# A change to a kernel

A Trainium2 kernel in Tile. Each change is traced through the code before it is run; then its result is given, and at the end why.

## The inputs

From the reference program:

~~~python
D_MODEL = 1024
BATCH = 1
SEQ = 1024
DEPTH = 1
ROPE_THETA = 10000.0
NORM_EPS = 1e-6
Q_BLOCK = 128
DIFF_HEADS = 4
DIFF_HEAD_DIM = 64
DIFF_V_DIM = 2 * DIFF_HEAD_DIM
DIFF_WIDTH = DIFF_HEADS * DIFF_V_DIM
DIFF_QK_COLS = DIFF_HEADS * 2 * DIFF_HEAD_DIM
MLA_HEADS = 4
MLA_NOPE = 128
MLA_ROPE = 64
MLA_V = 128
MLA_Q_RANK = 384
MLA_KV_RANK = 256
MLA_WIDTH = MLA_HEADS * MLA_V
SPLIT_SIZES = (DIFF_QK_COLS, DIFF_QK_COLS, DIFF_WIDTH, DIFF_WIDTH,
               MLA_Q_RANK, MLA_KV_RANK, MLA_ROPE, MLA_WIDTH,
               D_MODEL, D_MODEL)
IN_COLS = sum(SPLIT_SIZES)
kernel_name = "hybrid_diffattn_mla_gated_block"
_drawn_inputs = setup_inputs
def setup_inputs(seed: int = 0) -> dict:
    key = jax.random.key(seed)
    ks = jax.random.split(key, 20)
    L = DEPTH
    nrm = lambda k, shape, fan: jax.random.normal(k, shape, jnp.float32) * fan ** -0.5
    gain = lambda k, n: 1.0 + 0.05 * jax.random.normal(k, (L, n), jnp.float32)
    x = jax.random.normal(ks[0], (BATCH, SEQ, D_MODEL), jnp.float32)
    positions = jnp.broadcast_to(jnp.arange(SEQ, dtype=jnp.int32), (BATCH, SEQ))
    return {
        "x": x,
        "positions": positions,
        "norm_in": gain(ks[1], D_MODEL),
        "w_in": nrm(ks[2], (L, D_MODEL, IN_COLS), D_MODEL),
        "diff_lambda_q1": 0.1 * jax.random.normal(ks[3], (L, DIFF_HEAD_DIM), jnp.float32),
        "diff_lambda_k1": 0.1 * jax.random.normal(ks[4], (L, DIFF_HEAD_DIM), jnp.float32),
        "diff_lambda_q2": 0.1 * jax.random.normal(ks[5], (L, DIFF_HEAD_DIM), jnp.float32),
        "diff_lambda_k2": 0.1 * jax.random.normal(ks[6], (L, DIFF_HEAD_DIM), jnp.float32),
        "diff_subln": gain(ks[7], DIFF_V_DIM),
        "mla_q_norm": gain(ks[8], MLA_Q_RANK),
        "w_uq": nrm(ks[9], (L, MLA_Q_RANK, MLA_HEADS * (MLA_NOPE + MLA_ROPE)), MLA_Q_RANK),
        "mla_kv_norm": gain(ks[10], MLA_KV_RANK),
        "w_ukv": nrm(ks[11], (L, MLA_KV_RANK, MLA_HEADS * (MLA_NOPE + MLA_V)), MLA_KV_RANK),
        "w_proj_diff": nrm(ks[12], (L, DIFF_WIDTH, D_MODEL), DIFF_WIDTH),
        "w_proj_mla": nrm(ks[13], (L, MLA_WIDTH, D_MODEL), MLA_WIDTH),
        "w_out": nrm(ks[14], (L, D_MODEL, D_MODEL), D_MODEL),
        "norm_final": 1.0 + 0.05 * jax.random.normal(ks[15], (D_MODEL,), jnp.float32),
    }
def setup_inputs(seed=0):
    import zlib
    import numpy as np
    out = dict(_drawn_inputs(seed))
    spreads = {}
    factors = {'diff_lambda_q1': 8.0,
     'diff_lambda_k1': 5.994,
     'diff_lambda_q2': 64.0,
     'diff_lambda_k2': 2.751,
     'diff_subln': 12.041,
     'mla_q_norm': 8.0,
     'mla_kv_norm': 8.0}
    for name, (base, spread) in spreads.items():
        noise = np.random.default_rng([zlib.crc32(name.encode()), seed]).standard_normal(out[name].shape)
        drawn = base * np.exp(spread * noise) if base else spread * noise
        out[name] = __import__('jax').numpy.asarray(drawn.astype(out[name].dtype))
    for name, factor in factors.items():
        out[name] = (out[name] * factor).astype(out[name].dtype)
    return out
~~~

## The kernel

This version passes the check below. Parts that the changes do not touch are left out, as marked.

~~~python
import heapq
from collections import deque
import numpy as np
import concourse.bass as bass
import concourse.tile as tile
from concourse import mybir
F32 = mybir.dt.float32
F32R = mybir.dt.float32r
BF16 = mybir.dt.bfloat16
I32 = mybir.dt.int32
AF = mybir.ActivationFunctionType
ALU = mybir.AluOpType
PSUM = bass.MemoryType.PSUM
DRAM = bass.MemoryType.DRAM
P = 128
S = 1024
D = 1024
KD = D // P
NB = S // P
EPS = 1e-6
LAMBDA_INIT = 0.2
DIFF_SCALE = 64 ** -0.5
MLA_SCALE = 192 ** -0.5
MASKED = -1.0e30
ROW = 1 / 2.4
BIG = 3.0e38
MAGIC = float(np.float32(12582912.0))
TWO_PI = 2.0 * np.pi
# ... lines 29 to 31 left out
COARSE = 2048.0
PI_IN = 3.1415925
SWAP = [i ^ 1 for i in range(32)]
def f32(t):
    return t.bitcast(F32)
def emit(tc, a):
    nc = tc.nc
    V, A, G, T = nc.vector, nc.scalar, nc.gpsimd, nc.tensor
    def pool(name, side=None, space=None, bufs=1):
        kw = {}
        if side:
            kw["side"] = side
        if space is not None:
            kw["space"] = space
        return tc.alloc_tile_pool(name=name, bufs=bufs, reuse_waits="tile", **kw) if space is not DRAM \
            else tc.alloc_tile_pool(name=name, bufs=bufs, **kw)
    counter = [0]
    def nm(s):
        counter[0] += 1
        return f"{s}_{counter[0]}"
    def mk(p, shape, dt, tag, bufs=None):
        return p.tile(shape, dt, name=nm(tag), tag=tag, bufs=bufs)
    def one(p, shape, dt, name):
        return p.tile(shape, dt, name=name, tag=name, bufs=1)
# ... lines 56 to 58 left out
    def tick(ns):
        clock[0] += ns
        while later and clock[0] >= later[0][0]:
            heapq.heappop(later)[2]()
    def defer(ns, fn):
        counter[0] += 1
        heapq.heappush(later, (clock[0] + ns, counter[0], fn))
# ... lines 66 to 80 left out
    def drain():
        while queue or hook:
            fill(1.0)
    def flush():
        while later:
            heapq.heappop(later)[2]()
    def drive(gen):
        for gap in gen:
            fill(gap)
# ... lines 90 to 104 left out
    meanw = one(const, [P, 2], F32, "meanw")
    nhalf = one(const, [P, NB], F32, "nhalf")
    halfpi = one(const, [P, 1], F32, "halfpi")
    rstd = one(const, [P, NB], F32, "rstd")
    gsub = one(const, [P, 1], F32, "gsub")
    nlam = one(const, [P, 1], F32, "nlam")
    mask = one(const, [P, S], BF16, "mask")
    def rsqrt_mean(dst, ssq, n, w):
        V.tensor_scalar(ssq, ssq, 1.0 / n, EPS, op0=ALU.mult, op1=ALU.add)
        G.tensor_tensor(dst, ssq, nhalf[:, 0:w], op=ALU.pow)
    def split(hi, lo, src, eng=None):
        A.copy(hi, src)
        (eng or V).tensor_tensor(lo, src, f32(hi), op=ALU.subtract)
    def split_gain(hi, lo, src, gain):
        A.activation(hi, src, AF.Identity, scale=gain, bias=0.0)
        V.scalar_tensor_tensor(lo, src, gain, f32(hi), op0=ALU.mult, op1=ALU.subtract)
    def mm3(ps, lh, ll, rh, rl, first, last, skip=False):
        T.matmul(ps, lhsT=lh, rhs=rh, start=first, stop=False, skip_group_check=skip)
        T.matmul(ps, lhsT=lh, rhs=rl, start=False, stop=False, skip_group_check=skip)
        T.matmul(ps, lhsT=ll, rhs=rh, start=False, stop=last, skip_group_check=skip)
    def half(n):
        return slice(n * 512, n * 512 + 512)
    def blk(b):
        return slice(b * P, b * P + P)
    d_dv = [one(dram, [4, P, NB - 1, P], F32, f"d_dv{i}") for i in range(2)]
    d_df = one(dram, [4, P, 2, P], F32, "d_df")
    d_dr = one(dram, [NB, P, 512], F32, "d_dr")
    d_c = [one(dram, [6, P, S], F32, f"d_c{i}") for i in range(2)]
    d_cr = one(dram, [5, P, S], F32, "d_cr")
    d_qk = [one(dram, [4, P, S], F32, f"d_qk{h}") for h in range(4)]
    d_dg = one(dram, [4, P, S], F32, "d_dg")
    d_mv = [one(dram, [4, P, NB - 1, P], F32, f"d_mv{i}") for i in range(2)]
    d_mf = one(dram, [4, P, 2, P], F32, "d_mf")
    d_rope = one(dram, [2, P, S], F32, "d_rope")
# ... lines 139 to 141 left out
    d_t = [one(dram, [8, P, S], F32, f"d_t{i}") for i in range(2)]
    chores = deque()
    def chore():
        if chores:
            chores.popleft()()
    pt0 = pool("pt0", "left")
    rbc = one(pt0, [P, S], F32, "rbc")
# ... lines 149 to 152 left out
    def tmp(dt=F32):
        return mk(pst, [P, 512], dt, "t", 4)
    def block(name, i):
        return tuple(mk(ht, [P, 512], F32R, f"{name}{x}{i}", 1) for x in "hl")
    for name in ("b11", "t2", "b21", "t3", "b12", "t4", "b22"):
        comb[name] = [block(name, i) for i in range(4)]
    comb["t1"] = [None] * 4
    p0 = pool("p0", "right")
    ps0 = pool("ps0", space=PSUM)
    psd = [mk(ps0, [P, 512], F32, "bank", 8) for _ in range(NB)]
    cold = tmp(BF16)
    G.memset(cold, 0.0)
    for _ in range(8):
        T.matmul(psd[NB - 1], lhsT=cold[:, 0:P], rhs=cold, start=True, stop=True)
    KORD = (0, 4, 1, 5, 2, 6, 3, 7)
    def load_x(k):
        wr = mk(pw, [P, 512], F32, "wr", 6)
        xt = mk(p0, [P, S], F32, "big", 6)
        if k == 0:
            nc.sync.dma_start(xt[:, 0:256], a["xT"][k][:, 0:256])
            nc.scalar.dma_start(wr, a["w_dv"][k])
            nc.sync.dma_start(vecs, a["vecs"])
            nc.sync.dma_start(xt[:, 256:S], a["xT"][k][:, 256:S])
        else:
            nc.sync.dma_start(wr, a["w_dv"][k])
            nc.sync.dma_start(xt, a["xT"][k])
        return wr, xt
# ... lines 180 to 187 left out
    def names(k):
        return ("b11", "b12") if k < 4 else ("b21", "b22")
# ... lines 190 to 205 left out
    def sums_of(i):
        x1, x2 = loaded[2 * i][1], loaded[2 * i + 1][1]
        h0, h1 = half(0), half(1)
        def scale(x, k):
            A.activation(x, x, AF.Identity, scale=g_in[k], bias=0.0)
        def sub(out, p, q):
            V.tensor_tensor(out, p, q, op=ALU.subtract)
        def put(name, src):
            hi, lo = comb[name][i]
            split(hi, lo, src, G)
        def put_t1():
            comb["t1"][i] = block("b12", i)
            put("t1", x1[:, h0])
        yield scale(x1, i)
        yield scale(x2, i + 4)
# ... lines 221 to 227 left out
        yield put_t1()
    ssq = one(p0, [P, NB], F32, "ssq")
    rows = {}
    def load_row(b):
        rows[b] = mk(p0, [P, S], F32, "big", 6)
        nc.sync.dma_start(rows[b], a["x"][b])
    def square_row(b):
        junk = mk(pst, [P, S], BF16, "u", 3)
        A.activation(junk, rows.pop(b), AF.Square, accum_out=ssq[:, b:b + 1])
    def steps_of(gen):
        def step():
            next(gen, None)
        return step
    def add_chores(gen, n):
        f = steps_of(gen)
        chores.extend([f] * n)
    J_DQ, J_DK, J_DG, J_MG, J_GD, J_GM, J_C = 0, 4, 8, 12, 16, 24, 32
    xy = [(J_GD + j, J_GM + j) for j in range(8)]
# ... lines 246 to 252 left out
    def load_w_raw(u, which):
        if u < len(plan):
            for i, hf in which:
                t = mk(pw, [P, 512], F32, "wr", 6)
                nc.sync.dma_start(t.rearrange("p (k c) -> p k c", k=4), a["w_t"][plan[u][i]][:, 4 * hf:4 * hf + 4])
                raw_w[u, i, hf] = t
    def weights():
        def out(rhs, src, eng):
            wh = mk(pw, [P, 512], F32R, "wh", 4)
            wl = mk(pw, [P, 512], F32R, "wl", 4)
            split(wh, wl, src, eng)
            ready.append((wh, wl, rhs))
        def new(p_, q, op, eng):
            t = mk(pw, [P, 512], F32, "ws", 3)
            eng.tensor_tensor(t, p_, q, op=op)
            return t
        for u in range(len(plan)):
            a11, a21, a22, a12 = (raw_w.pop((u, *x)) for x in ((0, 0), (1, 0), (1, 1), (0, 1)))
            load_w_raw(u + 1, ((0, 0), (1, 0)))
            yield out("b11", a11, V)
            s1 = new(a21, a22, ALU.add, G)
            s2 = new(s1, a11, ALU.subtract, V)
            yield out("t2", s2, G)
            yield out("b21", a12, G)
            s3 = new(a11, a21, ALU.subtract, G)
            load_w_raw(u + 1, ((1, 1), (0, 1)))
            yield out("t3", s3, G)
            yield out("t1", s1, G)
            yield out("t4", a22, G)
            s4 = new(a12, s2, ALU.subtract, V)
            yield out("b22", s4, V)
    weight_steps = weights()
    def all_chores():
        while chores:
            chore()
    split_x(0)
    split_x(1)
    for s, k in enumerate(KORD):
        if s + 2 < 8:
            split_x(s + 2)
        wh, wl = wd.pop(s)
        if s % 2 == 0:
            add_chores(sums_of(s // 2), 10)
        for b in range(NB):
            hi, lo = comb[names(k)[b // 4]][k % 4]
            mm3(psd[b], hi[:, blk(b % 4)], lo[:, blk(b % 4)], wh, wl, s == 0, s == KD - 1)
            chore()
            if s == KD - 1:
                raw = tmp()
                A.copy(raw, psd[b])
                nc.sync.dma_start(d_dr[b], raw)
        if s == 0:
            loaded.append(load_x(KORD[5]))
        if s == 1:
            all_chores()
            loaded.append(load_x(KORD[6]))
            loaded.append(load_x(KORD[7]))
            nc.sync.dma_start(rc, a["ropec"])
        if s == 3:
            all_chores()
            load_w_raw(0, ((0, 0), (1, 0), (1, 1), (0, 1)))
            for b in range(2):
                load_row(b)
        if s == 5:
            all_chores()
            chores.extend([lambda b=b: square_row(b) for b in range(2)])
            for b in range(2, 4):
                load_row(b)
        if s == 6:
            next(weight_steps)
            next(weight_steps)
        if s == 7:
            next(weight_steps)
            chores.extend([lambda b=b: square_row(b) for b in range(2, 4)])
            all_chores()
            for b in range(4, NB):
                load_row(b)
    lam = one(p0, [P, 4, 64], F32, "lam")
    nc.sync.dma_start(lam, a["lam"].broadcast_to([P, 4, 64]))
    ls = one(p0, [P, 4], F32, "ls")
    lj = one(p0, [P, 2, 64], F32, "lj")
    def lambdas():
        for i in range(2):
            V.tensor_tensor_reduce(lj[:, i], lam[:, 2 * i], lam[:, 2 * i + 1], scale=1.0, scalar=0.0,
                                   op0=ALU.mult, op1=ALU.add, accum_out=ls[:, i:i + 1])
        A.activation(ls[:, 2:4], ls[:, 0:2], AF.Exp)
        V.tensor_tensor(nlam, ls[:, 3:4], ls[:, 2:3], op=ALU.subtract)
        V.tensor_scalar(nlam, nlam, LAMBDA_INIT, None, op0=ALU.subtract)
        V.tensor_scalar(gsub, g_sub, (1.0 - LAMBDA_INIT) * 0.25, None, op0=ALU.mult)
    chores.extend([lambda b=b: square_row(b) for b in range(4, NB)])
    chores.append(lambdas)
    ps0.release()
    psB = pool("psB", space=PSUM)
    CB = 6
    held = [0]
    def c_tile():
        while held[0] >= CB:
            chore()
        held[0] += 1
        return mk(pst, [P, 512], F32, "c", CB)
    def drop():
        held[0] -= 1
    def bankB():
        return mk(psB, [P, 512], F32, "mm", 6)
    def product(bank, start):
        wh, wl, rhs = ready.popleft()
        for i in range(4):
            hi, lo = comb[rhs][i]
            mm3(bank, wh[:, blk(i)], wl[:, blk(i)], hi, lo, start and i == 0, i == 3, not start)
            tick(3 * 226.7)
            chore()
            if i == 1:
                next(weight_steps, None)
    def unit(sink1, sink2, put):
        ba = bankB()
        product(ba, True)
        s1 = mk(pst, [P, 512], F32, "u", 3)
        A.copy(s1, ba)
        bb = bankB()
        product(bb, True)
        u2 = mk(pst, [P, 512], F32, "u", 3)
        V.tensor_tensor(u2, bb, s1, op=ALU.add)
        product(ba, False)
        put(sink1(0, ba, False), True)
        bc = bankB()
        product(bc, True)
        u3 = mk(pst, [P, 512], F32, "u", 3)
        V.tensor_tensor(u3, bc, u2, op=ALU.add)
        bd = bankB()
        product(bd, True)
        c22 = c_tile()
        V.tensor_tensor(c22, bd, u3, op=ALU.add)
        put(sink2(1, c22, True), False)
        be = bankB()
        product(be, True)
        c21 = c_tile()
        V.tensor_tensor(c21, be, u3, op=ALU.add)
        put(sink2(0, c21, True), False)
        product(bd, False)
        c12 = c_tile()
        V.tensor_tensor(c12, bd, u2, op=ALU.add)
        put(sink1(1, c12, True), False)
    def put_chores(steps, at_once):
        if at_once:
            chores.extendleft(reversed(steps))
        else:
            chores.extend(steps)
    def gated(src, n, owned, by=1.0):
        box = {}
        def first():
            g = box["g"] = src if owned else c_tile()
            if by == 1.0:
                V.tensor_tensor(g, src, rbc[:, half(n)], op=ALU.mult)
            else:
                V.scalar_tensor_tensor(g, src, by, rbc[:, half(n)], op0=ALU.mult, op1=ALU.mult)
        return box, first
    def sink_gate(i, j):
        def sink(n, src, owned):
            box, first = gated(src, n, owned)
            def second():
                A.activation(box["g"], box["g"], AF.Tanh, scale=0.5)
                nc.sync.dma_start(d_t[i][j][:, half(n)], box["g"])
                drop()
            return [first, second]
        return sink
    def sink_silu(dst, by):
        def sink(n, src, owned):
            box, first = gated(src, n, owned, by)
            def second():
                u = box["u"] = tmp()
                A.activation(u, box["g"], AF.Tanh, scale=0.5 / by)
            def third():
                u, g = box["u"], box["g"]
                V.scalar_tensor_tensor(g, u, 1.0, g, op0=ALU.add, op1=ALU.mult)
                nc.sync.dma_start(dst[:, half(n)], g)
                drop()
            return [first, lambda: (second(), third())]
        return sink
    def rotated(src, n, owned, box):
        def r1():
            t = box["t"] = tmp()
            V.stream_shuffle(t, src, SWAP)
        def r2():
            g = box["g"] = src if owned else c_tile()
            V.tensor_tensor(g, src, crs[:, half(n)], op=ALU.mult)
        def r3():
            V.tensor_tensor(box["t"], box["t"], srs[:, half(n)], op=ALU.mult)
        def r4():
            V.tensor_tensor(box["g"], box["g"], box["t"], op=ALU.add)
        return [lambda: (r1(), r2()), lambda: (r3(), r4())]
    def store_split(src, hi_d, lo_d):
        hi = mk(pst2, [P, 512], F32R, "uh", 2)
        lo = mk(pst2, [P, 512], F32R, "ul", 2)
        split(hi, lo, src)
        nc.sync.dma_start(hi_d, f32(hi))
        nc.sync.dma_start(lo_d, f32(lo))
    def sink_rope(hi_d, lo_d):
        def sink(n, src, owned):
            box = {}
            def last():
                store_split(box["g"], hi_d[:, half(n)], lo_d[:, half(n)])
                drop()
            return rotated(src, n, owned, box) + [last]
        return sink
    def sink_kr(n, src, owned):
        box = {}
        def last():
            store_split(box["g"], d_c[0][5][:, half(n)], d_c[1][5][:, half(n)])
            drop()
        return rotated(src, n, owned, box) + [last]
    cst = mk(psB, [P, 5, NB, 2], F32, "cst", 1)
    left_c = [10]
    def sink_c(t):
        def sink(n, src, owned):
            box = {}
            def first():
# ... lines 469 to 475 left out
                def sums():
                    for j in range(4):
                        T.matmul(cst[:, t, 4 * n + j], lhsT=q[:, blk(j)], rhs=meanw, start=True, stop=True)
                    left_c[0] -= 1
                    if not left_c[0]:
                        defer(1000, latent_norm)
                defer(3000, sums)
            return [first]
        return sink
    def spread(f, n, use):
# ... lines 486 to 494 left out
        def finish():
            b = mk(psB, [P, 512], F32, "tp", 1)
            T.matmul(b, lhsT=onesr, rhs=dg[0], start=True, stop=False)
            T.matmul(b, lhsT=onesr, rhs=dg[1], start=False, stop=True)
            use(b)
        defer(9000, finish)
    def latent_norm():
        cs = mk(pst2, [P, 5, NB], F32, "cs", 1)
        V.tensor_copy(cs, cst[:, :, :, 0])
        r2 = mk(pst2, [P, NB], F32, "r2", 1)
        V.tensor_tensor(r2, rstd, rstd, op=ALU.mult)
        jobs = []
        for name, ts, n_c in (("q", (0, 1, 2), 384), ("k", (3, 4), 256)):
            m = mk(pst2, [P, NB], F32, "m" + name, 1)
            V.tensor_tensor(m, cs[:, ts[0]], cs[:, ts[1]], op=ALU.add)
            if len(ts) > 2:
                V.tensor_tensor(m, m, cs[:, ts[2]], op=ALU.add)
            V.tensor_tensor(m, m, r2, op=ALU.mult)
            V.tensor_scalar(m, m, float(P) / n_c, EPS, op0=ALU.mult, op1=ALU.add)
            f = mk(pst2, [P, NB], F32, "f" + name, 1)
            G.tensor_tensor(f, m, nhalf, op=ALU.pow)
            V.tensor_tensor(f, f, rstd, op=ALU.mult)
            jobs += [(f, ts, n) for n in range(2)]
        def job(k):
# ... lines 519 to 521 left out
            def use(b):
                tiles = []
                for t in ts:
                    r = c_tile()
                    nc.sync.dma_start(r, d_cr[t][:, half(n)])
                    tiles.append(r)
                def scaled(t, r):
                    V.scalar_tensor_tensor(r, r, (g_q + g_kv)[t], b, op0=ALU.mult, op1=ALU.mult)
                def stored(t, r):
                    store_split(r, *(d[t][:, half(n)] for d in d_c))
                    drop()
                def steps():
                    for t, r in zip(ts, tiles):
                        chores.append(lambda t=t, r=r: scaled(t, r))
                        chores.append(lambda t=t, r=r: stored(t, r))
                    chores.append(lambda: job(k + 1))
                defer(4000, steps)
            spread(f, n, use)
        job(0)
    def rope_half(n):
        ang, r, kk, k2 = [mk(pst2, [P, 512], F32, f"r{i}", 1) for i in range(4)]
        pos = k2.bitcast(I32)
        nc.sync.dma_start(pos, a["positions"][:, half(n)].broadcast_to([P, 512]))
        yield
        V.tensor_copy(r, pos)
        V.tensor_scalar(ang, r, invf, None, op0=ALU.mult)
        yield
        V.tensor_scalar(kk, ang, 1.0 / (TWO_PI * COARSE), MAGIC, op0=ALU.mult, op1=ALU.add)
        V.tensor_scalar(kk, kk, MAGIC, None, op0=ALU.subtract)
        yield
        V.scalar_tensor_tensor(ang, kk, -COARSE * TP1, ang, op0=ALU.mult, op1=ALU.add)
        yield
        V.scalar_tensor_tensor(r, kk, -COARSE * (TWO_PI - TP1), ang, op0=ALU.mult, op1=ALU.add)
        yield
        V.tensor_scalar(k2, r, 1.0 / TWO_PI, MAGIC, op0=ALU.mult, op1=ALU.add)
        V.tensor_scalar(k2, k2, MAGIC, None, op0=ALU.subtract)
        yield
        V.scalar_tensor_tensor(r, k2, -TP1, ang, op0=ALU.mult, op1=ALU.add)
        yield
        for c in (TP2, TP3):
            V.scalar_tensor_tensor(r, kk, -COARSE * c, r, op0=ALU.mult, op1=ALU.add)
            yield
            V.scalar_tensor_tensor(r, k2, -c, r, op0=ALU.mult, op1=ALU.add)
            yield
        V.tensor_scalar(r, r, PI_IN, -PI_IN, op0=ALU.min, op1=ALU.max)
        A.activation(ang, r, AF.Abs)
        yield
        A.activation(kk, ang, AF.Sin, scale=-1.0, bias=halfpi)
        A.activation(k2, r, AF.Sin, scale=sgn)
        yield
        nc.sync.dma_start(d_rope[0][:, half(n)], kk)
        nc.sync.dma_start(d_rope[1][:, half(n)], k2)
        V.tensor_tensor(crs[:, half(n)], kk, rbc[:, half(n)], op=ALU.mult)
        yield
        V.tensor_tensor(srs[:, half(n)], k2, rbc[:, half(n)], op=ALU.mult)
    def have_rbc(n):
        def use(b):
            A.copy(rbc[:, half(n)], b)
            if n == 0:
                spread(rstd, 1, have_rbc(1))
            add_chores(rope_half(n), 15)
        return use
    def dv_block(b):
        r = c_tile()
        nc.sync.dma_start(r, d_dr[b])
        def parts_():
            V.tensor_scalar(r, r, rstd[:, b:b + 1], None, op0=ALU.mult)
            if b % 4 == 3:
                nc.sync.dma_start(d_df[:, :, b // 4, :].rearrange("h p c -> p h c"), r.rearrange("p (h c) -> p h c", h=4))
            if b < NB - 1:
                hi = mk(pst2, [P, 512], F32R, "uh", 2)
                lo = mk(pst2, [P, 512], F32R, "ul", 2)
                split(hi, lo, r)
                for i, v in enumerate((hi, lo)):
                    nc.sync.dma_start(d_dv[i][:, :, b, :].rearrange("h p c -> p h c"),
                                      f32(v).rearrange("p (h c) -> p h c", h=4))
            drop()
        defer(4000, lambda: chores.append(parts_))
    sinks = {}
    for h in range(4):
        sinks[J_DQ + h] = sink_rope(d_qk[h][0], d_qk[h][1])
        sinks[J_DK + h] = sink_rope(d_qk[h][2], d_qk[h][3])
        sinks[J_DG + h] = sink_silu(d_dg[h], 1.0)
        sinks[J_MG + h] = sink_silu(d_mg[h], 0.25)
    for j in range(8):
        sinks[J_GD + j] = sink_gate(0, j)
        sinks[J_GM + j] = sink_gate(1, j)
    for t in range(5):
        sinks[J_C + t] = sink_c(t)
    sinks[J_C + 5] = sink_kr
    rest = []
    def put_rest(steps, at_once):
        steps[0]()
        rest.extend(steps[1:])
    for u, (j1, j2) in enumerate(plan[:-1]):
        unit(sinks[j1], sinks[j2], put_chores)
        if u == 0:
            all_chores()
            rsqrt_mean(rstd, ssq, D, NB)
            p0.release()
            pst2 = pool("pst2", "left")
            crs = one(pst2, [P, S], F32, "crs")
            srs = one(pst2, [P, S], F32, "srs")
            spread(rstd, 0, have_rbc(0))
        if u == 8:
            V.memset(mask, 0.0)
            G.affine_select(out=mask, in_=mask, pattern=[[-1, S]], compare_op=ALU.is_ge, fill=MASKED,
                            base=S - P, channel_multiplier=1)
        if u in (4, 6):
            chores.extend([lambda b=b: dv_block(b) for b in range(2 * u - 8, 2 * u - 4)])
    all_chores()
    flush()
    all_chores()
    pst2.release()
    unit(*(sinks[j] for j in plan[-1]), put_rest)
    pw.release()
    ht.release()
    psB.release()
    wk = pool("wk", "right")
    pM = pool("pM", "right")
    pD = pool("pD", "right")
    ps = pool("ps", space=PSUM)
    for tag, width, bufs in (("sc", S, 2), ("pv", 512, 1), ("mm", 512, 2), ("tp", 512, 1)):
        for _ in range(bufs):
            mk(ps, [P, width], F32, tag, bufs)
    def bank():
        return mk(ps, [P, 512], F32, "mm", 2)
    def chunks(W):
        if W == 640:
            return [(0, 384), (384, 256)]
        out, c = [], 0
        while c < W:
            n = min(512, max(256, W - c))
            out.append((c, n))
            c += n
        return out
    def scores_tile(W):
        sc = mk(ps, [P, S], F32, "sc", 2)
        return sc[:, P:S] if W == 640 else sc
    def softmax(sc, W, scale, dst, sm):
        mn = mk(wk, [P, 1], F32, "mn", 4)
        V.tensor_tensor_reduce(sc[:, 0:W], sc[:, 0:W], mask[:, S - W:S], scale=-scale, scalar=BIG,
                               op0=ALU.add, op1=ALU.min, accum_out=mn)
        A.activation(dst, sc[:, 0:W], AF.Exp, scale=-1.0, bias=mn, accum_out=sm)
    probs = {}
    def values(key, g, v_of, tp_of, gap):
        nk = 4 * g + 4
        pr = [probs.pop((*key, i)) for i in range(4 * g, 4 * g + 4)]
        parts = {}
        def turn(kb):
            qs = [j for j in range(4) if 4 * g + j >= kb]
            off = qs[0] * P
            tp = tp_of(kb)
            for j in qs:
                T.transpose(tp[:, blk(j)], pr[j][:, blk(kb)], ident)
            tick(len(qs) * 109)
            if kb == nk - 1:
                pl = parts[kb] = mk(wk, [P, P], F32, "plast", 1)
                A.copy(pl, tp[:, 384:512])
            else:
                ph = mk(wk, [P, 512], F32R, "ph", 2)
                pl = mk(wk, [P, 512], F32R, "pl", 2)
                split(ph[:, off:512], pl[:, off:512], tp[:, off:512])
                parts[kb] = ph[:, off:512], pl[:, off:512], off
        turn(0)
        yield gap
        ov = mk(ps, [P, 512], F32, "pv", 1)
        for kb in range(nk):
            if kb + 1 < nk:
                turn(kb + 1)
            if kb == nk - 1:
                T.matmul(ov[:, 384:512], lhsT=v_of(kb), rhs=parts.pop(kb), start=False, stop=True)
                tick(4 * P * ROW)
            else:
                vh, vl = v_of(kb)
                ph, pl, off = parts.pop(kb)
                mm3(ov[:, off:512], vh, vl, ph, pl, kb == 0, False)
                tick(3 * (512 - off) * ROW)
# ... lines 700 to 702 left out
    def tp_any(kb):
        rot[0] += 1
        return bank() if rot[0] % 3 else mk(ps, [P, 512], F32, "tp", 1)
    def mixed(main, other, n):
        for x in main:
            yield x
            for _ in range(n):
                y = next(other, None)
                if y is not None:
                    yield y
    stacks, dvs, dgate = {}, {}, {}
    def load_stacks(h):
        st, kh, kl = stacks[h] = [[mk(pD, [P, S], F32R, f"{x}{m}", 1) for m in range(2)] for x in ("qs", "kh", "kl")]
        src = d_qk[h]
        for m in range(2):
            own, other = slice(64 * m, 64 * m + 64), slice(64 - 64 * m, 128 - 64 * m)
            nc.sync.dma_start(f32(st[m][own]), src[0][own])
            nc.sync.dma_start(f32(st[m][other]), src[1][own])
            for t, s_ in ((kh, src[2]), (kl, src[3])):
                nc.sync.dma_start(f32(t[m][own]), s_[own])
                nc.sync.dma_start(f32(t[m][other]), s_[own])
    def load_dv(h):
        vh = mk(pD, [P, NB - 1, P], F32R, "dvh", 1)
        vl = mk(pD, [P, NB - 1, P], F32R, "dvl", 1)
        vf = mk(pD, [P, 2, P], F32, "dvf", 1)
        nc.sync.dma_start(f32(vh), d_dv[0][h])
        nc.sync.dma_start(f32(vl), d_dv[1][h])
        nc.sync.dma_start(vf, d_df[h])
        dvs[h] = vh, vl, vf
        for g in range(2):
            dgate[h, g] = mk(pD, [P, 512], F32, "du", 2)
            nc.sync.dma_start(dgate[h, g], d_dg[h][:, half(g)])
# ... lines 735 to 737 left out
    def diff_scores(h, i):
        st, kh, kl = stacks[h]
        W = (i + 1) * P
# ... lines 741 to 743 left out
        sm = sums[h, i // 4]
        ea = probs["d", h, i] = mk(wk, [P, W], F32, f"e{i}", 1)
        eb = mk(pD, [P, S], F32, "eb", 2)
        for m, e in enumerate((ea, eb)):
            sc = scores_tile(W)
            for c0, n in chunks(W):
# ... lines 750 to 753 left out
        def combine():
            r = mk(wk, [P, 1], F32, "rs", 8)
            V.reciprocal(r, sm[1][:, j:j + 1])
            V.tensor_scalar(r, r, sm[0][:, j:j + 1], nlam, op0=ALU.mult, op1=ALU.mult)
            if j == 3:
                V.scalar_tensor_tensor(ea, eb[:, 0:W], r, ea, op0=ALU.mult, op1=ALU.add)
            else:
                G.tensor_scalar(eb[:, 0:W], eb[:, 0:W], r, 0.0, op0=ALU.mult, op1=ALU.add)
                G.tensor_tensor(ea, ea, eb[:, 0:W], op=ALU.add)
        return 4 * sum(n * ROW + 13 for _, n in chunks(W)), combine
    def diff_group_scores(h, g):
        pend = None
        for i in range(4 * g, 4 * g + 4):
            cost, combine = diff_scores(h, i)
            if pend:
                pend()
            pend = combine
            yield cost
        pend()
        yield 0
    def diff_norm(h, g, ov):
# ... lines 775 to 781 left out
        def variance():
            vb = mk(ps, [P, 512], F32, "tp", 1)
            for j in range(4):
                T.matmul(vb[:, 2 * j:2 * j + 2], lhsT=sq[:, blk(j)], rhs=meanw, start=True, stop=True)
            V.tensor_tensor(es, vb[:, 0:8].rearrange("p (a b) -> p a b", b=2)[:, :, 0], es, op=ALU.add)
            rv = mk(pD, [P, 4], F32, "rv", 2)
            G.tensor_tensor(rv, es, nhalf[:, 0:4], op=ALU.pow)
            defer(2500, lambda: diag(rv))
        def diag(rv):
            rh = mk(pD, [P, 4], F32R, "rvh", 2)
            rl = mk(pD, [P, 4], F32R, "rvl", 2)
            V.tensor_copy(rh, rv)
            V.tensor_tensor(rl, rv, f32(rh), op=ALU.subtract)
            dg = [mk(pD, [P, 512], F32R, x, 1) for x in ("dgh", "dgl")]
            for x, t in zip((rh, rl), dg):
                G.tensor_tensor(t.rearrange("p (a b) -> p a b", b=P), ident.unsqueeze(1).broadcast_to([P, 4, P]),
                                f32(x).unsqueeze(2).broadcast_to([P, 4, P]), op=ALU.mult)
            defer(6000, lambda: finish(dg))
        def finish(dg):
            bb = mk(ps, [P, 512], F32, "tp", 1)
            T.matmul(bb, lhsT=onesr, rhs=dg[0], start=True, stop=False)
            T.matmul(bb, lhsT=onesr, rhs=dg[1], start=False, stop=True)
            V.tensor_tensor(o, o, bb, op=ALU.mult)
            nc.sync.dma_start(d_od[h][:, half(g)], o)
        defer(5000, variance)
    def diff_values(h, g, gap):
        vh, vl, vf = dvs[h]
        ov = yield from values(("d", h), g, lambda kb: vf[:, g] if kb == 4 * g + 3 else (vh[:, kb], vl[:, kb]),
                               tp_any, gap)
        diff_norm(h, g, ov)
    for x in mixed(diff_group_scores(0, 0), iter(()), 0):
        tick(x)
        for _ in range(2):
            if rest:
                rest.pop(0)()
    while rest:
        rest.pop(0)()
    pst.release()
    pt0.release()
    pL = pool("pL", "left")
    cos = one(pL, [P, S], F32, "cosm")
    sin = one(pL, [P, S], F32, "sinm")
    ch = [one(pL, [P, S], F32R, f"ch{c}") for c in range(5)]
    cl = [one(pL, [P, S], F32R, f"cl{c}") for c in range(5)]
    krh = one(pM, [P, S], F32R, "krh")
    krl = one(pM, [P, S], F32R, "krl")
    def load_w(src, k, n, tag):
        wr = mk(pL, [P, k, n], F32, tag + "r", 2)
        nc.sync.dma_start(wr, src)
        wh = mk(pL, [P, k, n], F32R, tag + "h", 2)
        wl = mk(pL, [P, k, n], F32R, tag + "l", 2)
        return wh, wl, wr
    def split_w(ws):
        for wh, wl, wr in ws:
            split(wh, wl, wr, G)
    latent_w = {}
    def load_latent_w(h):
        out = latent_w[h] = [load_w(a["w_k"][h], 2, P, "wkn"), load_w(a["w_uq"][h], 3, P, "wqn")]
        if h % 2 == 0:
            out.append(load_w(a["w_uq"][4 + h // 2], 3, P, "wqn"))
    wvr = mk(pM, [P, 2, 512], F32, "qnh", 1)
    nc.sync.dma_start(wvr, a["w_v"])
    wvh = mk(pM, [P, 2, 512], F32R, "knh", 1)
    wvl = mk(pM, [P, 2, 512], F32R, "knl", 1)
    def load_c(c):
        for t, d in ((ch, d_c[0]), (cl, d_c[1])):
            nc.sync.dma_start(f32(t[c]), d[c])
    load_c(3)
    load_c(4)
    load_latent_w(0)
    nc.sync.dma_start(f32(krh), d_c[0][5])
    nc.sync.dma_start(f32(krl), d_c[1][5])
    for c in range(3):
        load_c(c)
    nc.sync.dma_start(cos, d_rope[0])
    nc.sync.dma_start(sin, d_rope[1])
    def up(w, src, use):
        wh, wl = w[:2]
        kn = len(src)
        for n in range(2):
            b = bank()
            for i, k in enumerate(src):
                mm3(b, wh[:, i], wl[:, i], ch[k][:, half(n)], cl[k][:, half(n)], i == 0, i == kn - 1)
                if i < kn - 1:
                    yield 3 * 512 * ROW
            use(b, n)
            yield 3 * 512 * ROW
    kns, qns, qrs, mvs = {}, {}, {}, {}
    def rotate(src, cos, sin):
        t1 = mk(wk, [P, 512], F32, "rt1", 1)
        t2 = mk(wk, [P, 512], F32, "rt2", 1)
        V.stream_shuffle(t2, src, SWAP)
        V.tensor_tensor(t1, src, cos, op=ALU.mult)
        G.tensor_tensor(t2, t2, sin, op=ALU.mult)
        G.tensor_tensor(t1, t1, t2, op=ALU.add)
        return t1
    def q_stack(t, st, c):
        own = [slice(64 * m, 64 * m + 64) for m in range(2)]
        for m in range(2):
            A.copy(st[m][own[m], c], t[own[m], :])
        for m in range(2):
            V.tensor_tensor(st[m][own[1 - m], c], t[own[m], :], f32(st[m][own[m], c]), op=ALU.subtract)
    def ups(h):
        w = latent_w.pop(h)
        if h % 2 == 0:
            st = [mk(pM, [P, S], F32R, f"mqs{m}", 1) for m in range(2)]
            qrs[h], qrs[h + 1] = st
            def use(b, n):
                t = rotate(b, cos[:, half(n)], sin[:, half(n)])
                defer(3500, lambda: q_stack(t, st, half(n)))
            yield from up(w[2], [0, 1, 2], use)
        kn = kns[h] = [mk(pM, [P, S], F32R, "kn" + x, 1) for x in "hl"]
        yield from up(w[0], [3, 4], lambda b, n: split(kn[0][:, half(n)], kn[1][:, half(n)], b))
        qn = qns[h] = [mk(pM, [P, S], F32R, "qn" + x, 1) for x in "hl"]
        yield from up(w[1], [0, 1, 2], lambda b, n: split(qn[0][:, half(n)], qn[1][:, half(n)], b))
        if h < 3:
            load_latent_w(h + 1)
    def up_values():
        for k in range(2):
            split(wvh[:, k], wvl[:, k], wvr[:, k], G)
        yield 0
        for b in range(NB):
            bk = bank()
            for k in range(2):
                mm3(bk, ch[3 + k][:, blk(b)], cl[3 + k][:, blk(b)], wvh[:, k], wvl[:, k], k == 0, k == 1)
                if k == 0:
                    yield 3 * 512 * ROW
            if b % 4 == 3:
                vf = mk(wk, [P, 512], F32, "u", 2)
                A.copy(vf, bk)
                nc.sync.dma_start(d_mf[:, :, b // 4, :].rearrange("h p c -> p h c"), vf.rearrange("p (h c) -> p h c", h=4))
            if b < NB - 1:
                hi = mk(wk, [P, 512], F32R, "u", 2)
                lo = mk(wk, [P, 512], F32R, "g", 2)
                split(hi, lo, bk)
                for i, v in enumerate((hi, lo)):
                    nc.sync.dma_start(d_mv[i][:, :, b, :].rearrange("h p c -> p h c"),
                                      f32(v).rearrange("p (h c) -> p h c", h=4))
            yield 3 * 512 * ROW
    def load_mv(h):
        vh = mk(pM, [P, NB - 1, P], F32R, "mvh", 1)
        vl = mk(pM, [P, NB - 1, P], F32R, "mvl", 1)
        vf = mk(pM, [P, 2, P], F32, "mvf", 1)
        nc.sync.dma_start(f32(vh), d_mv[0][h])
        nc.sync.dma_start(f32(vl), d_mv[1][h])
        nc.sync.dma_start(vf, d_mf[h])
        mvs[h] = vh, vl, vf
    def mla_scores(h, i):
        kn, qn, qr = kns[h], qns[h], qrs[h]
        W = (i + 1) * P
        e = probs["m", h, i] = mk(wk, [P, W], F32, f"e{i}", 1)
        sc = scores_tile(W)
        q = blk(i)
        for c0, n in chunks(W):
            c = slice(c0, c0 + n)
            T.matmul(sc[:, c], lhsT=qn[0][:, q], rhs=kn[0][:, c], start=True, stop=False)
            T.matmul(sc[:, c], lhsT=qn[0][:, q], rhs=kn[1][:, c], start=False, stop=False)
            T.matmul(sc[:, c], lhsT=qn[1][:, q], rhs=kn[0][:, c], start=False, stop=False)
            T.matmul(sc[:, c], lhsT=qr[:, q], rhs=krh[:, c], start=False, stop=False)
            T.matmul(sc[:, c], lhsT=qr[:, q], rhs=krl[:, c], start=False, stop=True)
        sm = mk(wk, [P, 1], F32, "sm", 8)
        softmax(sc, W, MLA_SCALE, e, sm)
        def normalise():
            r = mk(wk, [P, 1], F32, "rs", 8)
            V.reciprocal(r, sm)
            if i % 4 == 3:
                V.tensor_scalar(e, e, r, None, op0=ALU.mult)
            else:
                G.tensor_scalar(e, e, r, 0.0, op0=ALU.mult, op1=ALU.add)
        return 5 * sum(n * ROW + 13 for _, n in chunks(W)), normalise
    def mla_group_scores(h, g):
        pend = None
        for i in range(4 * g, 4 * g + 4):
            cost, normalise = mla_scores(h, i)
            if pend:
                pend()
            pend = normalise
            yield cost
        pend()
        yield 0
    def mla_values(h, g, gap):
        u = mk(wk, [P, 512], F32, "u", 2)
        nc.sync.dma_start(u, d_mg[h][:, half(g)])
        vh, vl, vf = mvs[h]
        ov = yield from values(("m", h), g, lambda kb: vf[:, g] if kb == 4 * g + 3 else (vh[:, kb], vl[:, kb]),
                               tp_any, gap)
        o = mk(wk, [P, 512], F32, "g", 2)
        V.tensor_tensor(o, ov, u, op=ALU.mult)
        if (h, g) != (3, 1):
            nc.sync.dma_start(d_om[h][:, half(g)], o)
        else:
            split(p3["o"][1][0][3][:, half(1)], p3["o"][1][1][3][:, half(1)], o)
    p3 = {}
    def merge_begin():
        p3["a"] = pool("p3a", "left")
        p3["o"] = [[], []], [[], []]
        for k in range(3):
            defer(4000 * k, lambda k=k: load_od(k))
        p3["w"] = deque()
        p3["plan"] = deque([(0, 0), (0, 1)] + [x for j in range(6) for x in ((1, j), (0, j + 2))] + [(1, 6), (1, 7)])
        for _ in range(2):
            load_p()
    def load_od(k):
        pa = p3["a"]
        r = mk(pa, [P, S], F32, "or", 1)
        nc.sync.dma_start(r, d_od[k])
        h_ = one(pa, [P, S], F32R, f"odh{k}")
        l_ = one(pa, [P, S], F32R, f"odl{k}")
        p3["o"][0][0].append(h_)
        p3["o"][0][1].append(l_)
        defer(3000, lambda: split(h_, l_, r, G))
    def load_p():
        if p3["plan"]:
            br, j = p3["plan"].popleft()
            pa = p3["a"]
            wr = mk(pa, [P, 4, P], F32, "wpr", 2)
            nc.sync.dma_start(wr, a[("w_pd", "w_pm")[br]][j])
            wh = mk(pa, [P, 4, P], F32R, "wph", 2)
            wl = mk(pa, [P, 4, P], F32R, "wpl", 2)
            split(wh, wl, wr, G)
            p3["w"].append((wh, wl))
    parts = {}
    def out_product(br, j, done):
# ... lines 1005 to 1018 left out
    def done_d(j, n, t, b):
        s_ = parts[j, n] = mk(p3["b"], [P, 512], F32, "part", 6)
        V.scalar_tensor_tensor(s_, t, 1.0, b, op0=ALU.add, op1=ALU.mult)
    def done_m(j, n, t, b):
        s_ = parts.pop((j, n))
        V.scalar_tensor_tensor(t, t, 1.0, b, op0=ALU.add, op1=ALU.mult)
        V.tensor_tensor(t, t, s_, op=ALU.add)
        split(mh[j][:, half(n)], ml[j][:, half(n)], t)
    split_w(latent_w[0])
    for h in range(4):
        more = ups(h)
        if h == 0:
            def first():
                yield from up_values()
                load_mv(0)
                yield from ups(0)
            more = first()
        else:
            split_w(latent_w[h])
            load_mv(h)
        queue.append(mixed(diff_group_scores(h, 1), more, 4 if h == 0 else 2))
        drive(diff_values(h, 0, 2500))
        drain()
        if h < 3:
            load_stacks(h + 1)
        queue.append(more)
        queue.append(mla_group_scores(h, 0))
        drive(diff_values(h, 1, 1300))
        drain()
        if h < 3:
            load_dv(h + 1)
        else:
            pL.release()
            merge_begin()
        queue.append(mla_group_scores(h, 1))
        drive(mla_values(h, 0, 1900))
        drain()
        if h < 3:
            queue.append(diff_group_scores(h + 1, 0))
            drive(mla_values(h, 1, 500))
        else:
            flush()
            pD.release()
            load_od(3)
            pb = p3["b"] = pool("p3b", "left")
            p3["o"][1][0].extend(one(pb, [P, S], F32R, f"omh{k}") for k in range(4))
            p3["o"][1][1].extend(one(pb, [P, S], F32R, f"oml{k}") for k in range(4))
            queue.append(out_product(0, 0, done_d))
            queue.append(out_product(0, 1, done_d))
            def take(k, n):
                r = mk(pb, [P, 512], F32, "omr", 3)
                nc.sync.dma_start(r, d_om[k][:, half(n)])
                defer(3500, lambda: split(p3["o"][1][0][k][:, half(n)], p3["o"][1][1][k][:, half(n)], r))
            for n in range(2):
                for k in range(4 - n):
                    defer(1500 * (4 * n + k), lambda k=k, n=n: take(k, n))
            drive(mla_values(3, 1, 700))
        drain()
    flush()
    pM.release()
    wk.release()
    p3c = pool("p3c", "right")
    mh = [one(p3c, [P, S], F32R, f"mh{j}") for j in range(8)]
    ml = [one(p3c, [P, S], F32R, f"ml{j}") for j in range(8)]
    EARLY = 3
# ... lines 1084 to 1086 left out
    def load_out(k):
        wr = mk(p3e, [P, D], F32, "wor", 2)
        nc.sync.dma_start(wr, a["w_out"][k])
        return wr
    def begin_out():
        raws = [load_out(k) for k in range(2)]
        split(woh[0], wol[0], raws[0])
        raws.append(load_out(2))
        split(woh[1], wol[1], raws[1])
        split(woh[2], wol[2], raws[2])
    defer(35000, begin_out)
    for j in range(6):
        queue.append(out_product(1, j, done_m))
        queue.append(out_product(0, j + 2, done_d))
    for j in (6, 7):
        queue.append(out_product(1, j, done_m))
    drain()
    flush()
    p3["b"].release()
    p3["a"].release()
# ... lines 1107 to 1110 left out
    def load_res(b):
        xr = mk(p3d, [P, D], F32, "xres", 4)
        nc.sync.dma_start(xr, a["x"][b])
        return xr
    def finish_half(xr, acc, s_, d):
        V.tensor_tensor(xr[:, half(d)], xr[:, half(d)], acc, op=ALU.add)
        junk = mk(p3d, [P, 512], BF16, "junk3", 1)
        A.activation(junk, xr[:, half(d)], AF.Square, accum_out=s_[:, d:d + 1])
        if d == 0:
            V.tensor_scalar(s_[:, 0:1], s_[:, 0:1], D * EPS, None, op0=ALU.add)
    def finish(b, xr, s_):
        V.tensor_scalar(s_[:, 1:2], s_[:, 1:2], s_[:, 0:1], 1.0 / D, op0=ALU.add, op1=ALU.mult)
        r_ = mk(p3d, [P, 1], F32, "r3", 2)
        G.tensor_tensor(r_, s_[:, 1:2], nhalf[:, 0:1], op=ALU.pow)
        for d in range(2):
            V.scalar_tensor_tensor(xr[:, half(d)], xr[:, half(d)], r_, nf[:, half(d)], op0=ALU.mult, op1=ALU.mult)
            (nc.sync, nc.scalar)[d].dma_start(a["out"][b][:, half(d)], xr[:, half(d)])
# ... lines 1128 to 1132 left out
    for k in range(KD):
        if k + 1 >= EARLY and k + 1 < KD:
            split(woh[k + 1], wol[k + 1], wos.popleft())
            if k + 3 < KD:
                wos.append(load_out(k + 3))
        for q in range(4):
            for d in range(2):
# ... lines 1140 to 1142 left out
    for q in range(4):
# ... lines 1144 to 1146 left out
        finish(q, res[q], s_)
    for b in range(4, NB - 1):
        xr = load_res(b)
        s_ = mk(p3d, [P, 2], F32, "s3", 4)
# ... lines 1151 to 1156 left out
        finish(b, xr, s_)
    b = NB - 1
    xr = load_res(b)
    s_ = mk(p3d, [P, 3], F32, "s3l", 1)
    quarters = (slice(0, 512), slice(512, 768), slice(768, 1024))
    for i, c in enumerate(quarters):
        w = c.stop - c.start
        acc = mk(ps3, [P, 512], F32, "acc", 8)
        for k in range(KD):
            mm3(acc[:, 0:w], mh[k][:, blk(b)], ml[k][:, blk(b)], woh[k][:, c], wol[k][:, c], k == 0, k == KD - 1)
        V.tensor_tensor(xr[:, c], xr[:, c], acc[:, 0:w], op=ALU.add)
        if i < 2:
            junk = mk(p3d, [P, 512], BF16, "junk3", 1)
            A.activation(junk[:, 0:w], xr[:, c], AF.Square, accum_out=s_[:, i:i + 1])
        else:
            sq = mk(p3d, [P, 256], F32, "sq3", 1)
            V.tensor_tensor_reduce(sq, xr[:, c], xr[:, c], scale=1.0, scalar=0.0, op0=ALU.mult, op1=ALU.add,
                                   accum_out=s_[:, i:i + 1])
        if i < 2:
            G.tensor_tensor(xr[:, c], xr[:, c], nf[:, c], op=ALU.mult)
        if i == 0:
            V.tensor_scalar(s_[:, 0:1], s_[:, 0:1], D * EPS, None, op0=ALU.add)
        if i == 1:
            V.tensor_tensor(s_[:, 0:1], s_[:, 0:1], s_[:, 1:2], op=ALU.add)
    V.tensor_scalar(s_[:, 2:3], s_[:, 2:3], s_[:, 0:1], 1.0 / D, op0=ALU.add, op1=ALU.mult)
    r_ = mk(p3d, [P, 1], F32, "r3", 2)
    G.tensor_tensor(r_, s_[:, 2:3], nhalf[:, 0:1], op=ALU.pow)
    A.activation(xr[:, quarters[0]], xr[:, quarters[0]], AF.Identity, scale=r_, bias=0.0)
    nc.scalar.dma_start(a["out"][b][:, quarters[0]], xr[:, quarters[0]])
    V.scalar_tensor_tensor(xr[:, quarters[2]], xr[:, quarters[2]], r_, nf[:, quarters[2]], op0=ALU.mult, op1=ALU.mult)
    nc.sync.dma_start(a["out"][b][:, quarters[2]], xr[:, quarters[2]])
    V.tensor_scalar(xr[:, quarters[1]], xr[:, quarters[1]], r_, None, op0=ALU.mult)
    nc.scalar.dma_start(a["out"][b][:, quarters[1]], xr[:, quarters[1]])
    ps3.release()
    p3d.release()
    p3e.release()
    p3c.release()
    const.release()
    dram.release()
def _rope_order():
    return np.array([(r % 2) * 32 + r // 2 for r in range(64)])
def _layout(inp):
    x = np.asarray(inp["x"])[0]
    w = np.asarray(inp["w_in"])[0]
    perm = _rope_order()
    off = np.cumsum([0, 512, 512, 512, 512, 384, 256, 64, 512, 1024, 1024])
    dq, dk, dv, dg, cq, ckv, kr, mg, gd, gm = [np.arange(off[i], off[i + 1]) for i in range(10)]
    dqp = dq.reshape(8, 64)[:, perm].reshape(-1)
    dkp = dk.reshape(8, 64)[:, perm].reshape(-1)
    cols = np.concatenate([dqp, dkp, dg, mg, gd, gm, cq, ckv, kr[perm], kr[perm]]).reshape(38, P)
    w3 = w.reshape(KD, P, -1)
    out = {
        "x": x.reshape(NB, P, D),
        "xT": x.T.reshape(KD, P, S),
        "w_dv": w3[:, :, dv],
        "w_t": w3[:, :, cols].transpose(2, 1, 0, 3),
    }
    uq = np.asarray(inp["w_uq"])[0].reshape(3, P, 4, 192)
    tiles = [uq[:, :, h, 0:P] for h in range(4)]
    for pr in range(2):
        tiles.append(np.concatenate([uq[:, :, 2 * pr + m, P:192][:, :, perm] for m in range(2)], axis=2))
    out["w_uq"] = np.stack(tiles).transpose(0, 2, 1, 3)
    ukv = np.asarray(inp["w_ukv"])[0].reshape(2, P, 4, 2, P)
    out["w_k"] = ukv[:, :, :, 0].transpose(2, 1, 0, 3)
    out["w_v"] = ukv[:, :, :, 1].reshape(2, P, 512).transpose(1, 0, 2)
    for n, s in (("w_pd", "w_proj_diff"), ("w_pm", "w_proj_mla")):
        out[n] = np.asarray(inp[s])[0].reshape(4, P, 8, P).transpose(2, 1, 0, 3)
    out["w_out"] = np.asarray(inp["w_out"])[0].reshape(KD, P, D)
    vecs = np.zeros((P, 20), np.float32)
    vecs[:, 0:8] = np.asarray(inp["norm_in"])[0].reshape(8, P).T
    vecs[:, 8] = np.asarray(inp["diff_subln"])[0]
    vecs[:, 9:12] = np.asarray(inp["mla_q_norm"])[0].reshape(3, P).T
    vecs[:, 12:14] = np.asarray(inp["mla_kv_norm"])[0].reshape(2, P).T
    out["vecs"] = vecs
    out["lam"] = np.stack([np.asarray(inp["diff_lambda_" + n])[0] for n in ("q1", "k1", "q2", "k2")])[None]
    out["norm_final"] = np.asarray(inp["norm_final"])[None]
    out["positions"] = np.asarray(inp["positions"])
    freq = (10000.0 ** (-np.arange(0, 64, 2) / 64)).astype(np.float32)
    r = np.arange(P)
    out["ropec"] = np.stack([freq[(r % 64) // 2], np.where(r % 2 == 0, -1.0, 1.0).astype(np.float32)], axis=1)
    return {k: np.ascontiguousarray(v) for k, v in out.items()}
def kernel(**inputs):
    import concourse.bacc as bacc
    from concourse.bass_utils import run_bass_kernel_spmd
    nc = bacc.Bacc("TRN2", target_bir_lowering=False, num_devices=1)
    arrays = {"in_" + k: v for k, v in _layout(inputs).items()}
    a = {k[3:]: nc.dram_tensor(k, v.shape, mybir.dt.from_np(v.dtype), kind="ExternalInput").ap()
         for k, v in arrays.items()}
    a["out"] = nc.dram_tensor("out", (NB, P, D), F32, kind="ExternalOutput").ap()
    with tile.TileContext(nc) as tc:
        emit(tc, a)
    r = run_bass_kernel_spmd(nc, [arrays], core_ids=[0])
    return r.results[0]["out"].reshape(1, S, D)
~~~

## The check

Each version is built for the chip and then run in the instruction-level simulator with its race detector on. The run must end, and the outputs must be finite and agree with the reference within bounds. A version can fail by a data race, a semaphore race, a deadlock, NaN or inf, wrong values, a read of memory that it has not written, or a refusal by the build. The simulator fills memory that was never written with NaN and refuses most reads of bytes that still belong to an earlier tile. Tile gives a tile its slot at its first write; tiles of one tag take their slots in the order in which the code first writes them, while other ready work may be reordered; a deadlock over slots is found when the kernel is built.

## Change 1, to the kernel above

~~~diff
--- before.py
+++ after.py
@@ -339,8 +339,9 @@
         V.tensor_tensor(nlam, ls[:, 3:4], ls[:, 2:3], op=ALU.subtract)
         V.tensor_scalar(nlam, nlam, LAMBDA_INIT, None, op0=ALU.subtract)
         V.tensor_scalar(gsub, g_sub, (1.0 - LAMBDA_INIT) * 0.25, None, op0=ALU.mult)
-    chores.extend([lambda b=b: square_row(b) for b in range(4, NB)])
-    chores.append(lambdas)
+    for i, b in enumerate(range(4, NB)):
+        defer(9000 + 1500 * i, lambda b=b: square_row(b))
+    defer(16000, lambdas)
     ps0.release()
     psB = pool("psB", space=PSUM)
     CB = 6
@@ -616,6 +617,7 @@
     for u, (j1, j2) in enumerate(plan[:-1]):
         unit(sinks[j1], sinks[j2], put_chores)
         if u == 0:
+            flush()
             all_chores()
             rsqrt_mean(rstd, ssq, D, NB)
             p0.release()
@@ -868,7 +870,7 @@
             yield 3 * 512 * ROW
     kns, qns, qrs, mvs = {}, {}, {}, {}
     def rotate(src, cos, sin):
-        t1 = mk(wk, [P, 512], F32, "rt1", 1)
+        t1 = mk(wk, [P, 512], F32, "rt1", 2)
         t2 = mk(wk, [P, 512], F32, "rt2", 1)
         V.stream_shuffle(t2, src, SWAP)
         V.tensor_tensor(t1, src, cos, op=ALU.mult)
@@ -1243,7 +1245,7 @@
     a = {k[3:]: nc.dram_tensor(k, v.shape, mybir.dt.from_np(v.dtype), kind="ExternalInput").ap()
          for k, v in arrays.items()}
     a["out"] = nc.dram_tensor("out", (NB, P, D), F32, kind="ExternalOutput").ap()
-    with tile.TileContext(nc) as tc:
+    with tile.TileContext(nc) as tc, tc.manual_schedule():
         emit(tc, a)
     r = run_bass_kernel_spmd(nc, [arrays], core_ids=[0])
     return r.results[0]["out"].reshape(1, S, D)
~~~

### Trace

1. The diff, hunk by hunk.
 - Squares of rows 4..7 and `lambdas` move from `chores` to `defer`. Touched: `ssq`, tags `u` (3 slots) and `big`, `lam`, `ls`, `lj`, `nlam`, `gsub`, and `g_sub`, which is read.
 - `flush()` goes in before `all_chores()` at `u == 0`.
 - Tag `rt1` in `wk` gets 2 slots instead of 1, 2048 bytes more per partition.
 - `tc.manual_schedule()` wraps `emit`. By its name, instructions stay in written order. The Trainium skill does not say.

2. Are the squares written before they are read? `tick(3 * 226.7)` adds 680.1 per step, and unit 0 has 7 products of 4 steps, 19,043 in all. Due times 9000, 10500, 12000 and 13500 fall at steps 14, 16, 18 and 20. `lambdas` (16000) falls at step 24, after `lam` is loaded. Any remainder is taken by `flush()`, before `rsqrt_mean(rstd, ssq, D, NB)` and `p0.release()`. Columns 0..3 were squared in the main loop. All eight are written first.

3. Does `junk` of tag `u` now collide with live `s1`, `u2`, `u3`? It used to run in product 1. Now:
 - `s1` is written after step 4 and last read after step 8, by `u2`'s add.
 - `u2` stays live to the end of the unit.
 - Square 4 takes a third slot at step 14. Nothing reads `junk`, so it frees at once. Square 5 follows at step 16.
 - `u3` comes after step 16 and needs one slot beside `u2`. Squares 6 and 7 share the remaining one.

 At most three are live. A strict ring would hand `u3` the slot of `u2`, but Tile allocates from free slots, and the counting in `held[0] >= CB` also relies on that.

4. `sink_c` is partly left out, so the tag of `q` is unseen. If it were `u`: `first` runs at step 13 (8841) and `sums` is due at 11841. At step 18 the heap pops `sums` before the square due at 12000. The slot frees in time even then.

5. Can `flush()` run something too early? Pending is only `sums`: by the times in step 2 the squares and `lambdas` have run by step 24. `sums` reads a `q` already written by its `first`. `latent_norm` needs `left_c` at 0 from 10, and one unit yields four sink calls. Nothing reading `rbc` is deferred yet. No early read.

6. With written order kept, does any tile wait for a slot whose last reader is written later? That would deadlock if the reader stands behind the waiting write on the same engine, or depends on it. Start-up, `big` with 6 slots:
 - The 7th and 8th `load_x` follow `all_chores()` at `s == 1`, by which `sums_of(0)` has ended.
 - Rows 0, 1 follow `sums_of(1)`, and rows 2, 3 follow `sums_of(2)`.
 - Rows 4..7 follow `sums_of(3)` and the squares of rows 0..3.

 `wr`: the prefetch at `s == 3` takes four slots after splits 0..5. In `weights`, the second prefetch comes after `s3` has read `a11` and `a21`. `wh` holds four: three prepared, a fourth at `i == 1`, and the fifth after the first product.

7. `rt1`: `use(b, 1)` can come 3 × 640 = 1920 after `use(b, 0)`, while `q_stack` is deferred by 3500. One slot would then block in written order. Two slots match the two halves, and the next pair comes two heads later. `t2` is consumed inside `rotate`.

8. `or` has one slot. `turn(0)` ticks 436, so the first `load_od` runs there and its split is due at 3436, before the next load at 4000. That load falls near 4596 (436 + 1463 + 1730 + 327 + 640, whichever way the gap is filled), so its split is due at 7596, before 8000. `fill` is left out, so the margin is estimated. `omr` has 3 slots: takes are 1500 apart and splits 3500 later, so the fourth take at 4500 follows the first split with about 1000 of slack.

9. Attention. `eb` has 2 slots and one pending `combine`. `e0`..`e3` are rewritten only after the group's `values` ended. `tp` and `mm` banks in `turn` are read at once, and `up` holds one `mm`, leaving the second. In `begin_out`, `load_out(2)` follows the split of `raws[0]`. `out_product` is left out, so its `load_p` order is unseen.

10. Space: `wk` about 42,100 bytes, `pM` 40,960, `pD` printed part 49,344, `pL` 64,512, constants about 3,900: near 200,800 of about 212,800 bytes. Unseen tiles of `diff_norm` come on top, so the total cannot be formed. Growth is 2048 bytes.

11. Weighing: no printed line closes a slot cycle, and the riskiest access, `junk` beside `u2` and `u3`, is closed by `s1` being dead after `u2`'s add. What remains is a deadlock in unseen lines under written order. The forecast is a pass.

Verdict before the run: it passes the check (chance of passing: 77 in 100).

### Result

The version passed the check. It also gave the right result on a Trainium2 chip.

## Why change 1 passed

A near version deadlocked:

~~~text
DeadlockException: Deadlock detected!
Tile rt1_1143_4661 (needed by I-4664, InstTensorTensor from kernel.py::876) is waiting for a slot of tag 'rt1' of pool 'wk' (bufs=1); all of that tag's slots are held by rt1_1125_4610.
Tile mm_1153_4695 (needed by I-4696, InstMatmult from kernel.py::122) is waiting for a slot of tag 'mm' of pool 'ps' (bufs=2); all of that tag's slots are held by mm_1137_4643, mm_1152_4686.
If the tiles on a line above must be live at the same time, raise bufs= for their tag or give some of them another tag.
  line 1248, in kernel: with tile.TileContext(nc) as tc, tc.manual_schedule():
~~~

From that version to this one:

~~~diff
--- before.py
+++ after.py
@@ -871,5 +871,5 @@
     kns, qns, qrs, mvs = {}, {}, {}, {}
     def rotate(src, cos, sin):
-        t1 = mk(wk, [P, 512], F32, "rt1", 1)
+        t1 = mk(wk, [P, 512], F32, "rt1", 2)
         t2 = mk(wk, [P, 512], F32, "rt2", 1)
         V.stream_shuffle(t2, src, SWAP)
~~~

The weakest place was `rotate` under `tc.manual_schedule()`. It returns `t1`, and `defer(3500, lambda: q_stack(t, st, half(n)))` writes that tile's last reads much later. Three yields of `3 * 512 * ROW` = 640 separate the two halves, 1920 if nothing else fills the time, so the second `rotate` can be written before the first `q_stack`.

With one slot, the second `V.tensor_tensor(t1, src, cos, op=ALU.mult)` waits for a release that stands behind it in written order. The near version says this: `rt1_1143_4661`, needed by I-4664, waits while `rt1_1125_4610` holds the only slot. The `mm` line follows from it: `mm_1137_4643` is likely the bank that the blocked instruction reads, and the reader of `mm_1152_4686` likely stands behind it. The versions differ only in `"rt1", 2`, which holds both halves; the next pair comes two heads later.

The kernel before the change has one slot too. There Tile could issue the ready `q_stack` work before the second write; written order removes that protection.

The rule comes from the code and the message: when written order is kept, a slot's last reader must be written before the write that reuses it if both are on the same engine, as the `V.tensor_tensor` calls of `q_stack` and `rotate` are, or if the reader depends on that write. The near version gave no program for a chip; the passing version was right on one.

The trace in hindsight. The forecast was right. Step 7 decided it: 1920 against 3500, one slot blocks, two match the halves; the near version's message confirms it. One number is false: step 8 gives `omr` about 1000 of slack, but the first `take` is itself written only at the 436 tick of `turn(0)`, so its split is due at 3936 and about 560 is left before 4500; the order still holds.

Step 4 rested on unseen `sink_c` and on unprinted `plan`. Step 6 relied on unseen `split_x` and took written order from the name `manual_schedule`; the deadlock supports that reading. Step 8's 4596 adds up, but "whichever way the gap is filled" is a guess, since `fill` is left out. Step 10's constants are partly unseen.

The pass settles, for this build, the doubts over `u`, `or`, `omr` and space: no slot cycle and no overflow. It does not confirm the estimated times.

To carry over. When a change makes Tile keep written order, check each tile whose reads are deferred: count how many such tiles are written before the first one's last read is written, and compare that with the tag's `bufs`.
